# A change to a kernel

A Trainium2 kernel in Tile for eight cores. Each change is traced through the code before it is run; then its result is given, and at the end why.

## The inputs

From the reference program:

~~~python
D_MODEL = 1024
BATCH = 1
SEQ = 1024
DEPTH = 1
HEAD_DIM = 64
N_HEADS = D_MODEL // HEAD_DIM
N_HEADS_SB = N_HEADS // 2
N_HEADS_DIL = N_HEADS - N_HEADS_SB
D_SB = N_HEADS_SB * HEAD_DIM
D_DIL = N_HEADS_DIL * HEAD_DIM
D_IN = 3 * D_SB + 3 * D_DIL
D_FF = 2816
DILATED_PATTERNS = ((128, 1), (512, 4), (2048, 16))
BLOCK = 128
ROPE_THETA = 10000.0
RMS_EPS = 1e-6
HALF_STEP = 0.5
kernel_name = 'hybrid_stickbreak_dilated_macaron'
_drawn_inputs = setup_float32
def setup_float32(seed: int = 0) -> dict:
    key = jax.random.key(0)
    ks = jax.random.split(key, 16)
    def normal(k, shape, scale):
        return jax.random.normal(k, shape, jnp.float32) * scale
    def gain(k, shape):
        return 1.0 + 0.02 * jax.random.normal(k, shape, jnp.float32)
    dm, df = D_MODEL ** -0.5, D_FF ** -0.5
    return {
        'x': normal(ks[0], (BATCH, SEQ, D_MODEL), 1.0),
        'ffn1_norm': gain(ks[1], (DEPTH, D_MODEL)),
        'ffn1_w_gate': normal(ks[2], (DEPTH, D_MODEL, D_FF), dm),
        'ffn1_w_up': normal(ks[3], (DEPTH, D_MODEL, D_FF), dm),
        'ffn1_w_down': normal(ks[4], (DEPTH, D_FF, D_MODEL), df),
        'mix_norm': gain(ks[5], (DEPTH, D_MODEL)),
        'w_in': normal(ks[6], (DEPTH, D_MODEL, D_IN), dm),
        'sb_out_norm': gain(ks[7], (DEPTH, D_SB)),
        'dil_out_norm': gain(ks[8], (DEPTH, D_DIL)),
        'w_out': normal(ks[9], (DEPTH, D_MODEL, D_MODEL), dm),
        'ffn2_norm': gain(ks[10], (DEPTH, D_MODEL)),
        'ffn2_w_gate': normal(ks[11], (DEPTH, D_MODEL, D_FF), dm),
        'ffn2_w_up': normal(ks[12], (DEPTH, D_MODEL, D_FF), dm),
        'ffn2_w_down': normal(ks[13], (DEPTH, D_FF, D_MODEL), df),
        'final_norm': gain(ks[14], (D_MODEL,)),
    }
def setup_float32(seed=0):
    import zlib
    import numpy as np
    out = dict(_drawn_inputs(seed))
    spreads = {}
    factors = {'ffn1_norm': 5.052,
     'sb_out_norm': 5.703,
     'dil_out_norm': 5.956,
     'ffn2_norm': 8.0,
     'final_norm': 2.873}
    for name, (base, spread) in spreads.items():
        noise = np.random.default_rng([zlib.crc32(name.encode()), seed]).standard_normal(out[name].shape)
        drawn = base * np.exp(spread * noise) if base else spread * noise
        out[name] = jnp.asarray(drawn.astype(out[name].dtype))
    for name, factor in factors.items():
        out[name] = (out[name] * factor).astype(out[name].dtype)
    return out
def setup_inputs():
    return {k: jnp.asarray(v).astype(jnp.bfloat16) for k, v in setup_float32(0).items()}
~~~

## The kernel

This version passes the check below.

~~~python
import numpy as np
import ml_dtypes
import concourse.bass as bass
import concourse.tile as tile
from concourse import mybir
from concourse.libnrt import (
    PhysicalAddress,
    get_dma_mask_from_physical,
    logical_to_physical_core_id,
)
BF = mybir.dt.bfloat16
FP = mybir.dt.float16
F32 = mybir.dt.float32
I32 = mybir.dt.int32
ALU = mybir.AluOpType
ACT = mybir.ActivationFunctionType
AX = mybir.AxisListType
ENG = mybir.EngineType
GROUPS = [list(range(8))]
D, S, EPS = 1024, 1024, 1e-6
NK = 8
NM = 11
def input_shard_spec():
    return {
        "ffn1_w_gate": (None, None, "hbm"),
        "ffn1_w_up": (None, None, "hbm"),
        "ffn1_w_down": (None, "hbm", None),
        "ffn2_w_gate": (None, None, "hbm"),
        "ffn2_w_up": (None, None, "hbm"),
        "ffn2_w_down": (None, "hbm", None),
    }
def _tables():
    half = 32
    inv = 10000.0 ** (-np.arange(half, dtype=np.float64) / half)
    ang = np.arange(S, dtype=np.float64)[None, :] * inv[:, None]
    cos = np.concatenate([np.cos(ang)] * 2, 0)
    sin = np.concatenate([np.sin(ang)] * 2, 0)
    one = np.ones((64, S))
    cos = np.concatenate([one, cos], 0)
    sin = np.concatenate([0.0 * one, sin], 0)
    ql = np.arange(128)[:, None]
    u = np.arange(S)[None, :]
    d = 896 + ql - u
    c = ((d >= 0) & (d <= 128)).astype(int)
    c = c + ((d >= 0) & (d <= 512) & (d % 4 == 0)) + ((d >= 0) & (d % 16 == 0))
    lnc = np.where(c > 0, 8.0 * np.log(np.maximum(c, 1)), -1e30).astype(np.float32)
    kp = np.arange(128)[:, None]
    kk = np.arange(128)[None, :]
    fold = (kp % 64 == kk % 64).astype(np.float32) / 1024
    tri = -(kp >= kk).astype(np.float16)
    ones = -np.ones((128, 128), np.float16)
    big = (1024.0 * np.eye(128)).astype(np.float16)
    neg = np.where(kp >= kk, -60000.0, 0.0).astype(np.float16)
    perm = np.zeros((128, 128), np.float32)
    for a in range(32):
        perm[64 + a + 32, 64 + a] = -1.0
        perm[64 + a, 64 + a + 32] = 1.0
    blk = np.zeros((128, 128), np.float32)
    blk[:64, 0] = 1.0 / 512
    blk[64:, 1] = 1.0 / 512
    ident = np.eye(128, dtype=np.float32)
    h = np.concatenate([tri, ones, big, neg], 1)
    b = np.concatenate([ident, perm, blk], 1).astype(ml_dtypes.bfloat16)
    cs = np.concatenate([cos, sin], 1).astype(ml_dtypes.bfloat16)
    return h, b, cs, lnc, fold
def _route(arm, to_rank):
    rank = arm.logical % 8
    dst = logical_to_physical_core_id(arm.logical - rank + to_rank(rank), arm.node_id_4)
    mask = get_dma_mask_from_physical(int(arm) % 128, dst)
    return PhysicalAddress.from_phys(dst, node_id=arm.node_id_4), rank, mask
class Flag:
    def __init__(self):
        self.t = None
class Order:
    LAT = {"PE": 0.3, "ACT": 0.2, "DVE": 0.15, "POOL": 0.1}
    AGAIN = {"PE": 0.0, "ACT": 0.1, "DVE": 0.07, "POOL": 0.0}
    def __init__(self, slots):
        self.free = dict.fromkeys(self.LAT, 0.0)
        self.slots = {k: [0.0] * n for k, n in slots.items()}
        self.turn = dict.fromkeys(slots, 0)
        self.held = {k: [] for k in slots}
        self.tasks = []
        self.table = None
        self.now = 0.0
        self.cur = None
        self.mode = "F"
    @staticmethod
    def _mode(q):
        return q[3] if len(q) > 3 else "F"
    def spawn(self, gen, prio=5, at=None):
        t = {"g": gen, "r": self.now if at is None else at, "p": prio, "q": None, "end": 0.0}
        t["same"], t["eng"] = t["r"], None
        self.tasks.append(t)
        self._advance(t)
    def _advance(self, t):
        prev, self.cur = self.cur, t
        try:
            t["q"] = next(t["g"])
        except StopIteration:
            self.tasks.remove(t)
        self.cur = prev
    def set(self, flag, delay=0.0):
        flag.t = self.cur["r"] + delay
    def rel(self, tag):
        k = self.held[tag].pop(0)
        self.slots[tag][k] = self.cur["end"]
    def run(self):
        while self.tasks:
            moved = True
            while moved:
                moved = False
                for t in list(self.tasks):
                    if t not in self.tasks:
                        continue
                    q = t["q"]
                    if q[0] == "wait" and q[1].t is not None:
                        t["r"] = max(t["r"], q[1].t)
                        t["same"] = max(t["same"], q[1].t)
                        self._advance(t)
                        moved = True
            best = None
            for t in self.tasks:
                q = t["q"]
                if q[0] == "op":
                    st = max(t["same"] if q[1] == t["eng"] else t["r"], self.free[q[1]])
                    if q[1] == "ACT" and len(q) > 3 and q[3] != self.table:
                        st += 1.3
                elif q[0] == "acq":
                    k = self.turn[q[1]]
                    if self.slots[q[1]][k] is None:
                        continue
                    st = max(t["r"], self.slots[q[1]][k])
                else:
                    continue
                late = 0.12 * t["p"]
                if q[0] == "op" and q[1] == "PE" and self._mode(q) != self.mode:
                    late += 0.4
                key = (st + late, t["p"])
                if best is None or key < best[0]:
                    best = (key, st, t)
            assert best is not None, [t["q"] for t in self.tasks]
            _, st, t = best
            q = t["q"]
            if q[0] == "acq":
                k = self.turn[q[1]]
                self.slots_free = self.slots[q[1]][k]
                self.turn[q[1]] = (k + 1) % len(self.slots[q[1]])
                self.slots[q[1]][k] = None
                self.held[q[1]].append(k)
                t["r"] = max(t["r"], st)
                t["same"] = max(t["same"], self.slots_free)
            else:
                self.now = st
                e = st + q[2]
                self.free[q[1]] = e
                if q[1] == "PE":
                    if self._mode(q) != self.mode:
                        self.mode = self._mode(q)
                        self.free[q[1]] = e = e + 0.11
                elif len(q) > 3:
                    self.table = q[3]
                t["end"] = e
                t["r"] = e + self.LAT[q[1]]
                t["eng"], t["same"] = q[1], e + self.AGAIN[q[1]]
            self._advance(t)
def kernel(tc: tile.TileContext, ins: dict, outs: list) -> None:
    nc = tc.nc
    with (
        tc.sbuf_pool(name="const", bufs=1) as cp,
        tc.sbuf_pool(name="wts", bufs=1) as wp,
        tc.sbuf_pool(name="act", bufs=1) as ap,
        tc.psum_pool(name="ps", bufs=1) as ps,
    ):
        sh = {}
        for h in range(2):
            sh["rx1", h] = ap.tile([128, 512], BF, name=f"rx1_{h}")
            sh["rx3", h] = ap.tile([128, 512], BF, name=f"rx3_{h}")
            sh["xall", h] = ap.tile([128, 8, NK, 64], BF, name=f"xall_{h}")
            sh["oall", h] = ap.tile([128, 8, 64], BF, name=f"oall_{h}")
            sh["xa", h] = ap.tile([128, 2, NK, 64], BF, name=f"xa_{h}")
        with tc.collective(
            replica_groups=GROUPS, shared_outs=[t[:] for t in sh.values()], sems=12
        ) as cc:
            with tc.manual_schedule(
                engines={ENG.PE, ENG.Activation, ENG.DVE, ENG.Pool}
            ):
                _body(nc, tc, cc, ins, outs[0], cp, wp, ap, ps, sh)
def _body(nc, tc, cc, ins, out, cp, wp, ap, ps, sh):
    th, tb, tcs, tln, tfo = _tables()
    th_d = nc.inline_tensor(th, name="tab_h")
    tb_d = nc.inline_tensor(tb, name="tab_b")
    tcs_d = nc.inline_tensor(tcs, name="tab_cs")
    tln_d = nc.inline_tensor(tln, name="tab_ln")
    tfo_d = nc.inline_tensor(tfo, name="tab_fo")
    names = [(n, h) for n in ("rx1", "ag", "a2a", "x2", "rx3", "y") for h in range(2)]
    sem = dict(zip(names, cc.sems))
    pid = nc.sync.partition_id()
    oth = nc.s_assert_within(pid + 1 - (pid % 2) * 2, 0, 7)
    def hold(d, after):
        tc.add_manual_dep(
            d.ins, after.ins.name,
            mybir.DependencyInfo(mybir.DependencyClass.Sync, mybir.DependencyReason.DATA),
            reason="prefetch behind the exchange",
        )
    class Ffn:
        def __init__(self, pre):
            self.wg = wp.tile([128, NK, NM * 128], BF, name="wg", tag="wg")
            self.wu = wp.tile([128, NK, NM * 128], BF, name="wu", tag="wu")
            self.wd = wp.tile([128, NM, D], BF, name="wd", tag="wd")
            sg = ins[pre + "_w_gate"][0].rearrange("(k p) f -> p k f", p=128)
            su = ins[pre + "_w_up"][0].rearrange("(k p) f -> p k f", p=128)
            sd = ins[pre + "_w_down"][0].rearrange("(m p) d -> p m d", p=128)
            self.src = {"g": (self.wg, sg), "u": (self.wu, su), "d": (self.wd, sd)}
        def load(self, which, a, b, k0=0, k1=NK, eng=nc.sync):
            t, s = self.src[which]
            if which == "d":
                return eng.dma_start(out=t[:, a:b, :], in_=s[:, a:b, :])
            c = slice(a * 128, b * 128)
            return eng.dma_start(out=t[:, k0:k1, c], in_=s[:, k0:k1, c])
    xin = ins["x"][0]
    early = tc.sbuf_pool(name="early", bufs=1)
    pools = [early.__enter__()]
    xt = [pools[-1].tile([128, D], BF, name=f"xt{h}") for h in range(2)]
    def load_x(h):
        nc.sync.dma_start(out=xt[h][0:64, :], in_=xin[bass.ds(pid * 64 + h * 512, 64), :])
        nc.sync.dma_start(out=xt[h][64:128, :], in_=xin[bass.ds(oth * 64 + h * 512, 64), :])
    warm = cp.tile([128, 512], BF, name="warm")
    nc.vector.memset(warm[:], 0.0)
    dummy = cp.tile([128, 1], F32, name="dummy")
    nc.scalar.activation(dummy[:], warm[:, 0:1], ACT.Sqrt)
    f1 = Ffn("ffn1")
    load_x(0)
    tabb = cp.tile([128, 384], BF, name="tabb")
    nc.scalar.dma_start(out=tabb[:], in_=tb_d[:, :])
    ident, perm, blk = tabb[:, 0:128], tabb[:, 128:256], tabb[:, 256:258]
    graw1 = cp.tile([8, 128], BF, name="graw1")
    nc.scalar.dma_start(out=graw1[:], in_=ins["ffn1_norm"][0, :].rearrange("(k p) -> k p", p=128))
    f1.load("g", 0, 2, 0, 4, nc.scalar)
    load_x(1)
    f1.load("g", 0, 2, 4, 8)
    f1.load("u", 0, 2)
    f1.load("g", 2, 4)
    f1.load("u", 2, 4)
    graw = cp.tile([8, 128], BF, name="graw")
    for nm, c0 in (("sb_out_norm", 0), ("dil_out_norm", 64)):
        nc.sync.dma_start(
            out=graw[:, c0 : c0 + 64], in_=ins[nm][0, :].rearrange("(k p) -> k p", p=64)
        )
    for a, b in ((4, 6), (6, 8), (8, 11)):
        f1.load("g", a, b)
        f1.load("u", a, b)
    for a, b in ((0, 4), (4, 8), (8, 11)):
        f1.load("d", a, b)
    xp = []
    for h in range(2):
        t = ap.tile([128, 512], BF, name=f"xp{h}")
        for c in range(2):
            nc.sync.dma_start(
                out=t[64 * c : 64 * c + 64, :],
                in_=xin[bass.ds(pid * 64 + h * 512, 64), c * 512 : c * 512 + 512],
            )
        xp.append(t)
    wide = {}
    def wide_gain(nm, src):
        t = cp.tile([128, 512], BF, name="g_" + nm)
        for c in range(2):
            nc.sync.dma_start(
                out=t[64 * c : 64 * c + 64, :],
                in_=src[c * 512 : c * 512 + 512].unsqueeze(0).to_broadcast([64, 512]),
            )
        wide[nm] = t
    wide_gain("mix", ins["mix_norm"][0])
    fold = cp.tile([128, 128], F32, name="fold")
    nc.sync.dma_start(out=fold[:], in_=tfo_d[:, :])
    win = cp.tile([128, NK, 384], BF, name="win")
    win_src = ins["w_in"][0].rearrange("(k p) f -> p k f", p=128)
    for slot, grp in enumerate((0, 3, 1, 4, 2, 5)):
        nc.sync.dma_start(
            out=win[:, :, slot * 64 : slot * 64 + 64],
            in_=win_src[:, :, bass.ds(pid * 64 + grp * 512, 64)],
        )
    gain = cp.tile([128, 16], F32, name="gain")
    epst = cp.tile([128, 1], F32, name="epst")
    nc.gpsimd.memset(epst[:], EPS)
    nhalf = cp.tile([128, 1], F32, name="nhalf")
    nc.gpsimd.memset(nhalf[:], -0.5)
    qscale = cp.tile([128, 1], F32, name="qscale")
    nc.gpsimd.memset(qscale[0:64, :], 0.125)
    nc.gpsimd.memset(qscale[64:128, :], 1.0)
    first_half = (-2, 2)
    SLOTS = dict(g=2, u=2, c=2, o=1, e=1)
    od = Order(SLOTS | dict(w=4, p=2, pT=2))
    def pst(shape, dtype, name, tag):
        return ps.tile(shape, dtype, name=name, tag=tag, bufs=SLOTS[tag])
    def wt(shape, dtype, name, bufs=1):
        return ap.tile(shape, dtype, name=name, tag=name, bufs=bufs)
    def lt(shape, dtype, name, bufs=1):
        return pools[-1].tile(shape, dtype, name=name, tag=name, bufs=bufs)
    def flags(*names):
        return {(n, h): Flag() for n in names for h in range(2)}
    fl = flags(
        "xT", "hT", "hT2", "rx1", "own1", "xall", "q", "k", "v", "sps", "oall", "xa", "rx3", "own3"
    )
    def op(e, us, table=None):
        return ("op", e, us) if table is None else ("op", e, us, table)
    def wait(f):
        return ("wait", f)
    def acq(tag):
        return ("acq", tag)
    def act(cols):
        return 0.06 + cols * 0.00084
    def rstd(ss, n, name, tag=None):
        y = wt(list(ss.shape), F32, "y" + name)
        v = wt(list(ss.shape), F32, "v" + name)
        yield op("DVE", 0.07)
        nc.vector.tensor_scalar(v[:], ss, EPS, None, op0=ALU.add)
        yield op("POOL", 0.35 + 0.16 * ss.shape[1])
        nc.gpsimd.tensor_tensor(
            y[:], v[:], nhalf[:].to_broadcast(list(ss.shape)), op=ALU.pow
        )
        if tag:
            od.rel(tag)
        return y
    def rstd_act(ss, n, name, tag=None):
        y = wt(list(ss.shape), F32, "y" + name)
        yield op("ACT", 0.2, "sqrt")
        nc.scalar.activation(y[:], ss, ACT.Sqrt, scale=1.0 if tag else 1.0 / n, bias=epst[:])
        if tag:
            od.rel(tag)
        yield op("DVE", 0.07)
        nc.vector.reciprocal(y[:], y[:])
        return y
    def gate_up(f, rhs, hT, a, b, fast, tags, done, prio):
        c = b - a
        yield acq(tags[0])
        pg = pst([128, 4, 128], F32, "pg", tags[0])
        yield acq(tags[1])
        pu = pst([128, 4, 128], F32, "pu", tags[1])
        mid = Flag()
        for w, p in ((f.wg, pg), (f.wu, pu)):
            for m in range(c):
                yield op("PE", 0.53)
                for k in range(NK):
                    nc.tensor.matmul(
                        p[:, m, :], w[:, k, (a + m) * 128 : (a + m + 1) * 128], rhs(k),
                        start=(k == 0), stop=(k == NK - 1),
                    )
            if p is pg:
                od.set(mid)
        full = Flag()
        od.set(full)
        def evict():
            sg = wt([128, 4, 128], F32, "sg", bufs=2)
            yield wait(mid)
            if fast:
                yield op("ACT", act(c * 128), "silu")
                nc.scalar.activation(sg[:, :c, :], pg[:, :c, :], ACT.Silu)
                od.rel(tags[0])
                yield wait(full)
                yield op("DVE", 0.07 + c * 0.1)
                nc.vector.tensor_tensor(hT[:, a:b, :], sg[:, :c, :], pu[:, :c, :], op=ALU.mult)
                od.rel(tags[1])
            else:
                yield op("ACT", act(c * 128), "exp")
                nc.scalar.activation(sg[:, :c, :], pg[:, :c, :], ACT.Tanh, scale=0.5)
                yield op("DVE", 0.07 + c * 0.133)
                nc.vector.scalar_tensor_tensor(
                    sg[:, :c, :], sg[:, :c, :], 1.0, pg[:, :c, :], op0=ALU.add, op1=ALU.mult
                )
                od.rel(tags[0])
                yield wait(full)
                yield op("DVE", 0.07 + c * 0.133)
                nc.vector.tensor_tensor(hT[:, a:b, :], sg[:, :c, :], pu[:, :c, :], op=ALU.mult)
                od.rel(tags[1])
            if done is not None:
                od.set(done)
        od.spawn(evict(), prio, at=mid.t)
    last_down = [None]
    def down(f, hT, own):
        t0 = 0 if own else 64
        yield acq("c")
        po = pst([128, 512], F32, "pdn", "c")
        for m in range(NM):
            yield op("PE", 0.268, "C")
            for c in range(2):
                last_down[0] = nc.tensor.matmul(
                    po[64 * c : 64 * c + 64, :], hT[:, m, t0 : t0 + 64],
                    f.wd[:, m, c * 512 : c * 512 + 512], start=(m == 0), stop=(m == NM - 1),
                )
        return po
    def to_peer(dst, src, sm):
        inc = None
        for arm in tc.SwitchCoreId([ENG.Pool], n=128):
            pa, rank, mask = _route(arm, lambda r: r ^ 1)
            cc.remote_dma(
                dst, src, remote_sem=sm, pid=pa.pnc, routing_id=pa.rid, dma_engine_mask=mask
            )
            inc = mask.bit_count()
        cc.wait_inc(sm, inc, acquire=[dst])
    def send_partner(po, rx, sm, factor, flag):
        tx = wt([128, 512], BF, "tx")
        yield op("ACT", act(512))
        nc.scalar.activation(tx[:], po[:], ACT.Copy, scale=factor)
        od.rel("c")
        yield op("POOL", 1.0)
        to_peer(rx[:], tx[:], sm)
        od.set(flag, 1.0)
    def norm_of(x, name, by_act=False):
        ss = wt([128, 1], F32, "ss" + name)
        junk = wt([128, 512], BF, "junk")
        yield op("ACT", act(512) + 0.1)
        nc.scalar.activation(junk[:], x[:], ACT.Square, accum_out=ss[:])
        yield acq("e")
        pf = pst([128, 1], F32, "pf", "e")
        yield op("PE", 0.15)
        nc.tensor.matmul(pf[:], fold[:], ss[:], start=True, stop=True)
        return (yield from (rstd_act if by_act else rstd)(pf[:], D, name, "e"))
    def transposed(x, r, dst, g):
        xn = []
        for b in range(2):
            cols = slice(256 * b, 256 * b + 256)
            xn.append(wt([128, 256], BF, f"xn{b}"))
            yield op("DVE", 0.33)
            nc.vector.scalar_tensor_tensor(
                xn[b][:], x[:, cols], r[:], g[:, cols], op0=ALU.mult, op1=ALU.mult
            )
        yield acq("e")
        pt = pst([128, 4, 128], BF, "ptx", "e")
        for b in range(2):
            yield op("PE", 0.13)
            for c in range(2):
                nc.tensor.transpose(
                    pt[:, 2 * b + c, :], xn[b][:, c * 128 : c * 128 + 128], ident
                )
        to = dst.rearrange("p (H c) t -> p c H t", H=2)
        src = pt[:].rearrange("p c (H t) -> p c H t", H=2)
        other = Flag()
        def second():
            yield op("DVE", 0.2)
            nc.vector.tensor_copy(to[:, 2:4], src[:, 2:4])
            od.set(other)
        od.spawn(second(), -8, at=od.cur["r"])
        yield op("ACT", act(256))
        nc.scalar.copy(to[:, 0:2], src[:, 0:2])
        yield wait(other)
        od.rel("e")
    pwm = pst([128, 512], F32, "pwm", "o")
    for i in range(22):
        nc.tensor.matmul(pwm[:], warm[:, 0:128], warm[:], start=True, stop=True)
    def gains_in(src, c0, n):
        yield acq("e")
        gp = pst([128, 32], BF, "gp", "e")
        yield op("PE", 0.1)
        nc.tensor.transpose(gp[:, :n], src[:], ident[:n, :n])
        yield op("DVE", 0.1)
        nc.vector.tensor_copy(gain[:, c0 : c0 + n], gp[:, :n])
        od.rel("e")
    xT = [lt([128, NK, 128], BF, f"xT{h}") for h in range(2)]
    def first_norm(h):
        ss = wt([128, 2], F32, f"ss0{h}")
        s1 = wt([128, 1], F32, f"s10{h}")
        junk = wt([128, 512], BF, "junk")
        junkv = lt([128, 512], BF, "junkv", bufs=2)
        sq = Flag()
        def on_act():
            yield op("ACT", act(512) + 0.1)
            nc.scalar.activation(junk[:], xt[h][:, 0:512], ACT.Square, accum_out=ss[:, 0:1])
            od.set(sq)
        od.spawn(on_act(), h)
        yield op("DVE", 0.6)
        nc.vector.scalar_tensor_tensor(
            junkv[:], xt[h][:, 512:], 1.0, xt[h][:, 512:], op0=ALU.mult, op1=ALU.mult,
            accum_out=ss[:, 1:2],
        )
        yield wait(sq)
        yield op("DVE", 0.07)
        nc.vector.tensor_tensor(s1[:], ss[:, 0:1], ss[:, 1:2], op=ALU.add)
        r = yield from rstd_act(s1[:], D, f"a{h}")
        xn = lt([128, D], BF, "xn0", bufs=2)
        def half(c, done):
            cols = slice(512 * c, 512 * c + 512)
            yield op("DVE", 0.27)
            nc.vector.tensor_scalar(xn[:, cols], xt[h][:, cols], r[:], None, op0=ALU.mult)
            yield acq("c")
            pt = pst([128, 4, 128], BF, "pt0", "c")
            yield op("PE", 0.27)
            for k in range(4):
                nc.tensor.transpose(
                    pt[:, k, :], xn[:, (4 * c + k) * 128 : (4 * c + k + 1) * 128], ident
                )
            if c == 0:
                yield op("DVE", 0.6)
                nc.vector.tensor_tensor(
                    xT[h][:, 0:4, :], pt[:],
                    gain[:, 0:4].unsqueeze(2).to_broadcast([128, 4, 128]), op=ALU.mult,
                )
            else:
                yield op("ACT", 1.0)
                for k in range(4):
                    nc.scalar.activation(
                        xT[h][:, 4 + k, :], pt[:, k, :], ACT.Copy, scale=gain[:, 4 + k : 5 + k]
                    )
            od.rel("c")
            od.set(done)
        od.spawn(half(1, fl["xT", h]), h, at=od.cur["r"])
        yield from half(0, Flag())
    hT = [wt([128, NM, 128], BF, f"hT{h}") for h in range(2)]
    xr = [wt([128, 512], F32, f"xr_{h}") for h in range(2)]
    xnT = [wt([128, NK, 64], BF, f"xnT{h}") for h in range(2)]
    def finish_residual(h, po, src, rx, fac):
        base = wt([128, 512], F32, "base")
        yield op("DVE", 0.6)
        nc.vector.tensor_tensor(base[:], src[:], rx[:], op=ALU.add)
        yield op("DVE", 0.6)
        nc.vector.scalar_tensor_tensor(
            xr[h][:], po[:], fac, base[:], op0=ALU.mult, op1=ALU.add
        )
        od.rel("c")
    def first_chain(h, po):
        yield wait(fl["rx1", h])
        yield from finish_residual(h, po, xp[h], sh["rx1", h], 0.5)
        r = yield from norm_of(xr[h], f"m{h}")
        yield from transposed(xr[h], r, xnT[h][:], wide["mix"])
        yield op("POOL", 4.0)
        cc.remote_dma_broadcast_einops(
            sh["xall", h][:], xnT[h][:], remote_sem=sem["ag", h], repeat="R p k t -> S p R k t"
        )
        cc.wait_inc(sem["ag", h], 16, acquire=[sh["xall", h][:]])
        od.set(fl["xall", h], 1.0)
    late = {}
    def late_tables():
        tabh = cp.tile([128, 512], FP, name="tabh")
        ds = [nc.sync.dma_start(out=tabh[:], in_=th_d[:, :])]
        cs = cp.tile([128, 2 * S], BF, name="cs")
        ds.append(nc.sync.dma_start(out=cs[:], in_=tcs_d[:, :]))
        lnc = cp.tile([128, S], F32, name="lnc")
        ds.append(nc.sync.dma_start(out=lnc[:], in_=tln_d[:, :]))
        for d in ds:
            hold(d, last_down[0])
        late.update(tabh=tabh, cs=cs, lnc=lnc)
    def ffn1():
        def G(h, a, b, done=None):
            yield from gate_up(
                f1, lambda k: xT[h][:, k, :], hT[h], a, b, True, "gu", done, 4
            )
        def D(h):
            po = yield from down(f1, hT[h], False)
            od.spawn(send_partner(po, sh["rx1", h], sem["rx1", h], 0.5, fl["rx1", h]), -10,
                     at=od.cur["r"])
            po = yield from down(f1, hT[h], True)
            od.set(fl["own1", h])
            od.spawn(first_chain(h, po), -10, at=od.cur["r"])
        yield wait(fl["xT", 0])
        yield from G(0, 0, 2)
        yield wait(fl["xT", 1])
        yield from G(1, 0, 2)
        yield from G(0, 2, 4)
        yield from G(1, 2, 4)
        yield from G(0, 4, 8)
        yield from G(1, 4, 8)
        yield from G(0, 8, 11, fl["hT", 0])
        yield wait(fl["hT", 0])
        yield from D(0)
        late_tables()
        yield from G(1, 8, 11, fl["hT", 1])
        yield wait(fl["hT", 1])
        yield from D(1)
    f2 = None
    qT, kT, v, raw = [], [], [], {}
    mixer = tc.sbuf_pool(name="mixer", bufs=1)
    def open_mixer():
        early.__exit__(None, None, None)
        pools.append(mixer.__enter__())
        qT.extend(lt([128, 512], BF, f"qT{h}") for h in range(2))
        kT.append(lt([128, S], BF, "kT"))
        v.append(lt([128, 8, 128], BF, "v"))
    todo = []
    def prefetch_start():
        nonlocal f2
        f2 = Ffn("ffn2")
        wout = cp.tile([128, NK, D], BF, name="wout")
        wo = ins["w_out"][0].rearrange("(h r p) d -> r h p d", h=2, p=64)
        late["wout"] = wout
        cuts = ((0, 2), (2, 4), (4, 6), (6, 8), (8, 11))
        todo.extend((q,) for q in range(8))
        todo.extend((w, a, b, k, k + 4) for a, b in cuts for w in "gu" for k in (0, 4))
        todo.extend(("d", a, a + 1) for a in range(NM))
        late["wo"] = wo
    def prefetch(n, after):
        after = [after] * 3
        for _ in range(min(n, len(todo))):
            piece = todo.pop(0)
            if len(piece) > 1:
                d = f2.load(*piece)
            else:
                d = nc.sync.dma_start(
                    out=late["wout"][:, piece[0], :], in_=late["wo"][piece[0]]
                )
            hold(d, after[0])
            after = after[1:] + [d]
    def load_fgain():
        wide_gain("final", ins["final_norm"])
    scaled = Flag()
    def scale_wout():
        for q in range(8):
            w = late["wout"][:, q, :]
            if q % 2:
                yield op("DVE", 0.36)
                nc.vector.tensor_scalar(w, w, gain[:, 8 + q : 9 + q], None, op0=ALU.mult)
            else:
                yield op("ACT", act(1024))
                nc.scalar.activation(w, w, ACT.Copy, scale=gain[:, 8 + q : 9 + q])
        od.set(scaled)
    def rope(h, which, p):
        r_ = lt([128, 512], BF, "raw", bufs=2)
        yield op("ACT", act(512))
        nc.scalar.activation(
            r_[:], p[:], ACT.Copy, scale=qscale[:] if which == 0 else 1.0
        )
        od.rel("c")
        dst = qT[h][:] if which == 0 else kT[0][:, h * 512 : h * 512 + 512]
        yield acq("c")
        p = pst([128, 512], F32, "prp", "c")
        yield op("PE", 0.27)
        nc.tensor.matmul(p[:], perm, r_[:], start=True, stop=True)
        t1 = lt([128, 512], BF, "t1")
        t2 = lt([128, 512], BF, "t2")
        cs = late["cs"]
        yield op("DVE", 0.34)
        nc.vector.tensor_tensor(t1[:], r_[:], cs[:, h * 512 : h * 512 + 512], op=ALU.mult)
        yield op("DVE", 0.6)
        nc.vector.tensor_tensor(
            t2[:], p[:], cs[:, S + h * 512 : S + h * 512 + 512], op=ALU.mult
        )
        od.rel("c")
        yield op("DVE", 0.34)
        nc.vector.tensor_tensor(dst, t1[:], t2[:], op=ALU.add)
        od.set(fl["qk"[which], h])
    def v_rows(h, p):
        vT = lt([128, 512], BF, "vT", bufs=2)
        yield op("ACT", act(512))
        nc.scalar.activation(vT[:], p[:], ACT.Copy)
        od.rel("c")
        yield acq("e")
        pt = pst([128, 4, 128], BF, "pvt", "e")
        yield op("PE", 0.27)
        for t in range(4):
            nc.tensor.transpose(pt[:, t, :], vT[:, t * 128 : t * 128 + 128], ident)
        yield op("DVE", 0.34)
        nc.vector.tensor_copy(v[0][:, 4 * h : 4 * h + 4, :], pt[:])
        od.rel("e")
        od.set(fl["v", h])
    def qkv(h):
        yield wait(fl["xall", h])
        yield wait(fl["own1", 1])
        for which in range(3):
            yield acq("c")
            if h == 0 and which == 0:
                open_mixer()
            p = pst([128, 512], F32, "pqk", "c")
            first = None
            for k in range(NK):
                yield op("PE", 0.263)
                mm = nc.tensor.matmul(
                    p[:], win[:, k, 128 * which : 128 * which + 128], sh["xall", h][:, :, k, :],
                    start=(k == 0), stop=(k == NK - 1),
                )
                first = first or mm
            if which == 0:
                if h == 0:
                    prefetch_start()
                    prefetch(8, first)
                    wide_gain("ffn2", ins["ffn2_norm"][0])
                    prefetch(2, first)
                    od.spawn(scale_wout(), 0, at=od.cur["r"] + 5)
                else:
                    prefetch(len(todo), first)
                    load_fgain()
            od.spawn(rope(h, which, p) if which < 2 else v_rows(h, p), first_half[h], at=od.cur["r"])
    def sb_z(h, i):
        o = max(0, 128 * i - 512 * h)
        pz = pst([128, 512], F32, "pz", "u")
        nc.tensor.matmul(
            pz[:, o:], kT[0][0:64, 128 * i : 128 * i + 128], qT[h][0:64, o:],
            start=True, stop=True,
        )
        return pz, o
    def sb_mask(h, i, pz, o):
        if i >= 4 * h:
            nc.tensor.matmul(
                pz[:, o : o + 128], late["tabh"][:, 256:384], late["tabh"][:, 384:512],
                start=False, stop=False, skip_group_check=True,
            )
    sp, run, zms, pTs, ws = {}, {}, {}, {}, {}
    fr = {(h, i): Flag() for h in range(2) for i in range(8)}
    fs = {(h, i): Flag() for h in range(2) for i in range(8)}
    fw = {(h, i): Flag() for h in range(2) for i in range(8)}
    used = {i: Flag() for i in range(4)}
    read = {j: Flag() for j in range(4)}
    fz = [Flag() for _ in range(8)]
    fp = [Flag() for _ in range(8)]
    def softplus(h, i, pz, o):
        t = lt([128, 512], FP, f"sp{i}")
        sp[h, i] = t
        yield op("ACT", act(512 - o), "sp")
        nc.scalar.activation(t[:, o:], pz[:, o:], ACT.Softplus)
        od.rel("u")
        od.set(fs[h, i])
        if i == 0:
            od.set(fl["sps", h])
    def runs(h):
        last = 4 * h + 3
        od.set(fr[h, last])
        for i in range(last - 1, -1, -1):
            yield wait(fs[h, i + 1])
            on = max(0, 128 * (i + 1) - 512 * h)
            if i == last - 1:
                run[h, i] = (sp[h, last], on)
                od.set(fr[h, i])
                continue
            if h == 1 and i < 4:
                yield wait(used[i])
            rt = lt([128, 512], FP, f"run{i}")
            prev, po_ = run[h, i + 1]
            yield op("DVE", 0.07 + (512 - po_) * 0.00052)
            nc.vector.tensor_tensor(
                rt[:, po_:], sp[h, i + 1][:, po_:], prev[:, po_:], op=ALU.add
            )
            if on < po_:
                yield op("DVE", 0.1)
                nc.vector.tensor_copy(rt[:, on:po_], sp[h, i + 1][:, on:po_])
            run[h, i] = (rt, on)
            od.set(fr[h, i])
    def dl_max(h, j, piece, pd, c0, c1):
        if piece == 0:
            zms[j] = (
                lt([128, 128 * (j % 4 + 5)], F32, f"zm{j % 4}"),
                lt([128, 2], F32, f"m{j % 4}"),
                lt([128, 1], F32, f"mm{j % 4}"),
            )
        zm, m, mm = zms[j]
        l0 = (7 - j) * 128
        yield op("DVE", 0.07 + (c1 - c0) * 0.00104)
        nc.vector.tensor_tensor_reduce(
            zm[:, c0:c1], pd[:, : c1 - c0], late["lnc"][:, l0 + c0 : l0 + c1],
            1.0, -3.0e38, ALU.add, ALU.max, m[:, piece : piece + 1],
        )
        od.rel("g")
        if c1 == 128 * (j + 1):
            if piece == 1:
                yield op("DVE", 0.07)
                nc.vector.tensor_tensor(m[:, 0:1], m[:, 0:1], m[:, 1:2], op=ALU.max)
            yield op("DVE", 0.07)
            nc.vector.tensor_scalar(mm[:], m[:, 0:1], -0.125, None, op0=ALU.mult)
            od.set(fz[j])
    def scores(h):
        yield wait(fl["q", h])
        yield wait(fl["k", h])
        od.spawn(runs(h), first_half[h] - 1, at=od.cur["r"])
        last = 4 * h + 3
        for s in range(last + 1):
            i = last - s
            j, piece = (s, 0) if h == 0 else (4 + s // 2, s % 2)
            if h == 1 and i < 4:
                yield wait(used[i])
            if h == 1 and piece == 0:
                yield wait(read[j - 4])
            yield acq("u")
            yield acq("g")
            c0, c1 = 512 * piece, min(128 * (j + 1), 512 * piece + 512)
            w = 512 - max(0, 128 * i - 512 * h)
            yield op("PE", max(w, c1 - c0) * 0.00052, "R")
            pz, o = sb_z(h, i)
            pd = pst([128, 512], F32, "pd", "g")
            q0 = 128 * j - 512 * h
            nc.tensor.matmul(
                pd[:, : c1 - c0], qT[h][64:128, q0 : q0 + 128], kT[0][64:128, c0:c1],
                start=True, stop=True,
            )
            sb_mask(h, i, pz, o)
            od.spawn(softplus(h, i, pz, o), first_half[h] - 1, at=od.cur["r"])
            od.spawn(dl_max(h, j, piece, pd, c0, c1), first_half[h] - 1, at=od.cur["r"])
        for j in range(4 * h, 4 * h + 4):
            od.spawn(dl_row(h, j), first_half[h])
        od.spawn(sb_rows(h), first_half[h])
        od.spawn(values(h), first_half[h])
    def dl_row(h, j):
        yield wait(fl["sps", h])
        yield wait(fz[j])
        yield acq("p")
        n = 128 * (j + 1)
        zm, _, mm = zms[j]
        p = lt([128, S], BF, "p", bufs=2)
        den = lt([128, 1], F32, "den", bufs=4)
        yield op("ACT", act(n) + 0.2, "exp")
        nc.scalar.activation(
            p[:, :n], zm[:, :n], ACT.Exp, bias=mm[:], scale=0.125, accum_out=den[:]
        )
        if h == 0:
            od.set(read[j])
        yield op("DVE", 0.07)
        nc.vector.reciprocal(den[:], den[:])
        yield op("DVE", 0.07 + n * 0.0003)
        nc.vector.tensor_scalar(p[:, :n], p[:, :n], den[:], None, op0=ALU.mult)
        yield acq("c")
        pt = pst([128, 8, 128], BF, "ptd", "c")
        yield op("PE", 0.066 * (j + 1) + 0.05)
        for i in range(j + 1):
            nc.tensor.transpose(pt[:, i, :], p[:, i * 128 : i * 128 + 128], ident)
        od.rel("p")
        yield acq("pT")
        pT = lt([128, 8, 128], BF, "pT", bufs=2)
        yield op("DVE", 0.07 + n * 0.00052)
        nc.vector.tensor_copy(pT[:, : j + 1, :], pt[:, : j + 1, :])
        od.rel("c")
        pTs[j] = pT
        od.set(fp[j])
    def sb_rows(h):
        yield wait(fl["sps", h])
        for i in range(4 * h + 4):
            yield wait(fr[h, i])
            yield acq("w")
            yield acq("u")
            o = max(0, 128 * i - 512 * h)
            yield op("PE", (512 - o) * 0.00155 + 0.11, "R")
            pz, o = sb_z(h, i)
            sb_mask(h, i, pz, o)
            nc.tensor.matmul(
                pz[:, o:], late["tabh"][:, 0:128], sp[h, i][:, o:], start=False, stop=False,
                skip_group_check=True,
            )
            if (h, i) in run:
                rt, on = run[h, i]
                nc.tensor.matmul(
                    pz[:, on:], late["tabh"][:, 128:256], rt[:, on:], start=False, stop=False,
                    skip_group_check=True,
                )
            if h == 0:
                od.set(used[i])
            od.spawn(sb_exp(h, i, pz, o), first_half[h] - 1, at=od.cur["r"])
            if i >= 3:
                yield wait(fw[h, i - 3])
    def sb_exp(h, i, pz, o):
        w = lt([128, 512], BF, "w", bufs=4)
        yield op("ACT", act(512 - o), "exp")
        nc.scalar.activation(w[:, o:], pz[:, o:], ACT.Exp)
        od.rel("u")
        ws[h, i] = (w, o)
        od.set(fw[h, i])
    def values(h):
        yield wait(fl["v", h])
        yield acq("o")
        po = pst([128, 512], F32, "po", "o")
        n = 1 + h
        for s in range(4):
            sb = range(n * s, n * s + n)
            j = 4 * h + s
            for i in sb:
                yield wait(fw[h, i])
            yield wait(fp[j])
            a, b = [], []
            for i in sb:
                w, o = ws[h, i]
                a.append((po[0:64, o:], v[0][:, i, 0:64], w[:, o:], i == 0, i == 0, i > 0))
            q0 = 128 * s
            for i in range(j + 1):
                b.append(
                    (po[64:128, q0 : q0 + 128], v[0][:, i, 64:128], pTs[j][:, i, :],
                     i == 0, i == j, False)
                )
            yield op("PE", max(0.27 * n, 0.066 * (j + 1)), "C")
            while a or b:
                for x, c in ((a, 1), (b, 4)):
                    for _ in range(c):
                        if x:
                            o_, l_, r_, s_, e_, c_ = x.pop(0)
                            nc.tensor.matmul(o_, l_, r_, start=s_, stop=e_, skip_group_check=c_)
            for _ in sb:
                od.rel("w")
            od.rel("pT")
        oT = lt([128, 512], BF, "oT")
        other = Flag()
        def second():
            yield op("DVE", 0.34)
            nc.vector.tensor_copy(oT[:, 256:], po[:, 256:])
            od.set(other)
        od.spawn(second(), 0, at=od.cur["r"])
        yield op("ACT", act(256))
        nc.scalar.activation(oT[:, 0:256], po[:, 0:256], ACT.Copy)
        yield wait(other)
        od.rel("o")
        yield op("POOL", 1.2)
        cc.remote_dma_broadcast_einops(
            sh["oall", h][:], oT[:].rearrange("p (s t) -> p s t", s=8),
            remote_sem=sem["a2a", h], rearrange="R p S t -> S p R t",
        )
        cc.wait_inc(sem["a2a", h], 16, acquire=[sh["oall", h][:]])
        od.set(fl["oall", h], 1.2)
    def out_proj(h):
        yield wait(fl["oall", h])
        oall, xa = sh["oall", h], sh["xa", h]
        sq = wt([128, 8, 64], BF, "sq")
        rs = {}
        ready = Flag()
        def scales():
            yield op("DVE", 0.34)
            nc.vector.tensor_tensor(sq[:], oall[:], oall[:], op=ALU.mult)
            yield acq("c")
            pss = pst([128, 2], F32, "pss", "c")
            yield op("PE", 0.3, "C")
            for q in range(8):
                for c in range(2):
                    nc.tensor.matmul(
                        pss[64 * c : 64 * c + 64, :], sq[:, q, :], blk, start=(q == 0),
                        stop=(q == 7),
                    )
            rs["y"] = yield from rstd(pss[:], 512, "o", "c")
            od.set(ready)
        od.spawn(scales(), -16, at=od.cur["r"])
        yield wait(scaled)
        yield acq("e")
        yield acq("o")
        pw = (pst([128, 512], F32, "pwe", "e"), pst([128, 512], F32, "pwo", "o"))
        for q in range(8):
            yield op("PE", 0.268, "Q")
            for b in range(2):
                rows = slice(64 * b, 64 * b + 64)
                for c in range(2):
                    nc.tensor.matmul(
                        pw[b][64 * c : 64 * c + 64, :], oall[rows, q, :],
                        late["wout"][rows, q, c * 512 : c * 512 + 512], start=(q == 0),
                        stop=(q == 7),
                    )
        yield wait(ready)
        for b in range(2):
            yield op("DVE", 0.6)
            nc.vector.scalar_tensor_tensor(
                xr[h][:], pw[b][:], rs["y"][:, b : b + 1], xr[h][:], op0=ALU.mult, op1=ALU.add
            )
            od.rel("eo"[b])
        r = yield from norm_of(xr[h], "f")
        yield from transposed(xr[h], r, xa[:, 0], wide["ffn2"])
        yield op("POOL", 1.0)
        to_peer(xa[:, 1], xa[:, 0], sem["x2", h])
        od.set(fl["xa", h], 1.0)
    yalls = [sh["xall", h][:].rearrange("p r k t -> p r (k t)") for h in range(2)]
    yo = [wt([128, 512], BF, f"yo{h}") for h in range(2)]
    def to_first(h):
        yall = yalls[h]
        sm = sem["y", h]
        for arm in tc.SwitchCoreId([ENG.Pool], n=128):
            pa, rank, mask = _route(arm, lambda r: 0)
            cc.remote_dma(
                yall[:, rank, :], yo[h][:], remote_sem=sm, pid=pa.pnc, routing_id=pa.rid,
                dma_engine_mask=mask,
            )
            if rank == 0:
                base = arm.logical
                total = sum(
                    get_dma_mask_from_physical(
                        logical_to_physical_core_id(base + q, arm.node_id_4), int(arm) % 128
                    ).bit_count()
                    for q in range(8)
                )
                cc.wait_inc(sm, total, acquire=[yall[:, :, :]])
    def final(h, po):
        yield wait(fl["rx3", h])
        yield from finish_residual(h, po, xr[h], sh["rx3", h], 0.25)
        r = yield from norm_of(xr[h], "y", h == 1)
        yield op("DVE", 0.6)
        nc.vector.scalar_tensor_tensor(
            yo[h][:], xr[h][:], r[:], wide["final"][:], op0=ALU.mult, op1=ALU.mult
        )
        yield op("POOL", 1.2)
        to_first(h)
        for c in range(2):
            if h == 1 and c == 1:
                yield op("ACT", 0.1)
            (nc.sync, nc.scalar if h == 1 else nc.sync)[c].dma_start(
                out=out[0, h * 512 : h * 512 + 512, c * 512 : c * 512 + 512].rearrange(
                    "(r t) f -> t r f", t=64
                ),
                in_=yalls[h][64 * c : 64 * c + 64, :, :],
            )
    def ffn2():
        tags = {0: "gg", 1: "gu"}
        for h in range(2):
            yield wait(fl["xa", h])
            for a, b in ((0, 4), (4, 8), (8, 11)):
                yield from gate_up(
                    f2, lambda k: sh["xa", h][:, :, k, :], hT[h], a, b, False, tags[h],
                    fl["hT2", h] if b == NM else None, 4,
                )
            if h == 1:
                yield op("ACT", 0.05, "sqrt")
                nc.scalar.activation(dummy[:], epst[:], ACT.Sqrt)
            yield wait(fl["hT2", h])
            po = yield from down(f2, hT[h], False)
            od.spawn(send_partner(po, sh["rx3", h], sem["rx3", h], 0.25, fl["rx3", h]), 0,
                     at=od.cur["r"])
            po = yield from down(f2, hT[h], True)
            od.spawn(final(h, po), 0, at=od.cur["r"])
    od.table = "sqrt"
    od.free.update(PE=7.0, ACT=4.0, DVE=2.0)
    od.spawn(gains_in(graw1, 0, 8), 0, at=4.0)
    od.spawn(gains_in(graw, 8, 8), 0, at=22.0)
    od.spawn(first_norm(0), 0, at=5.1)
    od.spawn(first_norm(1), 1, at=6.3)
    od.spawn(ffn1(), 4)
    for h in range(2):
        od.spawn(qkv(h), first_half[h] + 1)
        od.spawn(scores(h), first_half[h])
        od.spawn(out_proj(h), -9)
    od.spawn(ffn2(), 6)
    od.run()
    mixer.__exit__(None, None, None)
~~~

## The check

Each version is built for the chip and then run in the instruction-level simulator with its race detector on. The run must end, and the outputs must be finite and agree with the reference within bounds. A version can fail by a data race, a semaphore race, a deadlock, NaN or inf, wrong values, a read of memory that it has not written, or a refusal by the build. The simulator fills memory that was never written with NaN and refuses most reads of bytes that still belong to an earlier tile. Tile gives a tile its slot at its first write; tiles of one tag take their slots in the order in which the code first writes them, while other ready work may be reordered; a deadlock over slots is found when the kernel is built. The race detector takes semaphore waits and drains, with what follows from them, as order. Queue order serves between TensorE's matmuls and transposes, except in the row-tile case below; on another engine it does not order a compute instruction's write after an earlier compute instruction's read, whatever the distance. It also counts as data races, when nothing orders them, two engines on one PSUM bank and 32-partition quadrant, reads included; two matmuls from different row tiles of one tiling mode into one bank and quadrant; and two Pool instructions in which different Q7 cores both read or both write the same 16 partitions, the cores being counted from each operand's start partition. A wait on an engine's compute instruction covers its earlier compute instructions. Most reads of SBUF or PSUM bytes last written under another tensor's name are refused, padding included.

## Change 1, to the kernel above

~~~diff
--- before.py
+++ after.py
@@ -73,6 +73,7 @@
         self.t = None
 class Order:
     LAT = {"PE": 0.3, "ACT": 0.2, "DVE": 0.15, "POOL": 0.1}
+    WINDOW = 0.3
     AGAIN = {"PE": 0.0, "ACT": 0.1, "DVE": 0.07, "POOL": 0.0}
     def __init__(self, slots):
         self.free = dict.fromkeys(self.LAT, 0.0)
@@ -118,13 +119,16 @@
                         t["same"] = max(t["same"], q[1].t)
                         self._advance(t)
                         moved = True
-            best = None
+            ready = []
             for t in self.tasks:
                 q = t["q"]
+                rank = t["p"]
                 if q[0] == "op":
                     st = max(t["same"] if q[1] == t["eng"] else t["r"], self.free[q[1]])
                     if q[1] == "ACT" and len(q) > 3 and q[3] != self.table:
                         st += 1.3
+                    if q[1] == "PE" and self._mode(q) != self.mode:
+                        rank += 3
                 elif q[0] == "acq":
                     k = self.turn[q[1]]
                     if self.slots[q[1]][k] is None:
@@ -132,14 +136,13 @@
                     st = max(t["r"], self.slots[q[1]][k])
                 else:
                     continue
-                late = 0.12 * t["p"]
-                if q[0] == "op" and q[1] == "PE" and self._mode(q) != self.mode:
-                    late += 0.4
-                key = (st + late, t["p"])
-                if best is None or key < best[0]:
-                    best = (key, st, t)
-            assert best is not None, [t["q"] for t in self.tasks]
-            _, st, t = best
+                ready.append((st, rank, t, q[1]))
+            assert ready, [t["q"] for t in self.tasks]
+            first = min(ready, key=lambda c: c[0])
+            st, _, t, _ = min(
+                (c for c in ready if c[3] == first[3] and c[0] <= first[0] + self.WINDOW),
+                key=lambda c: (c[1], c[0]),
+            )
             q = t["q"]
             if q[0] == "acq":
                 k = self.turn[q[1]]
@@ -600,6 +603,9 @@
             after = after[1:] + [d]
     def load_fgain():
         wide_gain("final", ins["final_norm"])
+    def preload():
+        yield op("ACT", 0.1, "sp")
+        nc.scalar.activation(dummy[:], epst[:], ACT.Softplus)
     scaled = Flag()
     def scale_wout():
         for q in range(8):
@@ -668,6 +674,7 @@
                 first = first or mm
             if which == 0:
                 if h == 0:
+                    od.spawn(preload(), 9, at=od.cur["r"])
                     prefetch_start()
                     prefetch(8, first)
                     wide_gain("ffn2", ins["ffn2_norm"][0])
~~~

### Trace

1. Hunks in order.
 - `WINDOW = 0.3` is a host-side constant.
 - `run()`: the single key `st + late` becomes a list `ready`; the earliest start picks an engine or tag, then the lowest `rank` within 0.3 wins, then the lowest `st`. A PE mode change adds 3 to rank. This alters the emission order on PE, ACT, DVE and Pool, and so the first-write order of every tag.
 - `preload()` adds one ACT instruction writing `dummy` [128,1] F32 from `epst`.
 - `qkv`: the preload is spawned once, at h=0, which=0, priority 9.

2. Is the selection valid Python? `ready` holds `(st, rank, t, q[1])`; both `min` calls use a key, so dicts are never compared. Engine names and tags such as "c" and "g" are distinct strings. The first candidate always satisfies its own filter, so the second `min` is never empty. `_` is only a throwaway name.

3. Preload operands. `epst` is written by `nc.gpsimd.memset(epst[:], EPS)` before `od.run()`. `dummy` is written by ACT at the start, here, and in `ffn2`; nothing reads it. Softplus of 1e-6 is finite, and SBUF to SBUF on ACT is legal. Neighbours: the rope copy has no table, and `softplus` wants the same "sp" table. Closed.

4. What does order put at risk? Tile tracks dependencies from emission order, so a read emitted before its write is one danger, and a one-buffer tag interleaved on one queue is another. The read side is run first.
 - `gain[:, 0:8]`: `gains_in` is ready on PE at 7.0. `first_norm(0)`: DVE 5.1–5.7, sum near 5.8, ACT at 6.02, reciprocal at 6.42 (rank 0 now beats `first_norm(1)` at 6.3), half 0 scales 6.56–6.83, PE ready 6.98, so both start at 7.0 with rank 0. `gains_in` stands earlier in the list and goes first: 7.0–7.1, DVE ready 7.4. Half 0's multiply is ready about 7.67. If `first_norm(1)` takes DVE 7.1–7.7, both then start at 7.7 and list order again gives `gains_in`. Half 1's ACT read is near 7.94. The write precedes.
 - `gain[:, 8:16]` is spawned at 22; `scale_wout` follows the end of ffn1, past 40. Priority 0 beats ffn1's 4.

5. Pool change: `open_mixer()` closes `early` after `yield wait(fl["own1", 1])`, which is set after the last `down` of ffn1. All gate matmuls reading `xT` are emitted by then, on any ordering. f2 tiles on tags `wg`, `wu`, `wd` come after it too.

6. Could `ffn2` read weights before `prefetch(len(todo), first)` is emitted? That needs `xa` of half 0, which needs attention, the exchange and projection of half 0. `qkv(1)` starts about 11 after ffn1's end E and its first group closes near E+13; `xa` is far later. Not reached.

7. Could `dl_max` piece 1 precede piece 0? `zms[j]` is set when piece 0 is spawned, since a generator advances to its first yield. Equal rank; piece 0 has the earlier or equal `st`, and ties go to list order. So `m[:, 0:1]` is written before the max.

8. Reused `sp{i}`, `run{i}`, `zm`: the writers wait on `used[i]` and `read[j - 4]`. `used[0]` is set after `yield wait(fr[h, i])` for i=0, hence after all of `runs(0)`. These flags bind emission whatever the ranks.

9. PSUM tags: apart from `pwm`, written before `od.run()`, each first write follows an `acq`, and `rel` follows the emission of the last reader, so live tiles never exceed `SLOTS`. `sg` has 2 buffers: a third gate group must acquire "u", released only after an earlier group's last `sg` read. For "gg" one group exists at a time.

10. Cycle of acquires? `out_proj(0)` holds "o" and needs `scales` to get "c"; `dl_row` 6 and 7 may hold both "c" while waiting for "pT"; `values(1)` frees "pT" but needs "o". `values(1)` is spawned together with those rows and takes "o" at once if free. If `out_proj(0)` took it earlier, `scales` asks for "c" about 0.5 later at priority -16, before rows 4 and 5 have filled "pT". Rows go in order j=4, 5, 6, 7 by equal rank and list position, so "pT" goes to the rows `values` wants first.

11. One-buffer tags without acquire: `base`, `tx`, `xn0`, `xn1` belong to chains of the two halves, separated by about 9 in ffn1 and by whole halves later. `junk` is never read. `t1` and `t2` are the tight ones: `t1`, `t2` and the add all run on DVE, so another rope's `t1` between them would wait for an add behind it.

12. Rope, half 0. q ends at E+2.1; ACT to E+2.89; PE about E+3.15–3.42; DVE ready E+3.72. `first_chain(1)` has its two 0.33 scalings near E+3.78 and, at rank -10, takes DVE until E+4.51. Then `t1` to 4.85, `t2` 4.92–5.52. Rope k: its matmuls end near E+4.47, ACT 4.77–5.26 (preload ran near 4.2), "c" at 5.46 ahead of v by rank, PE to 5.73, DVE ready 6.03. The q add starts at 5.59, or about 5.72 behind `second`; it starts before 6.03 and is picked by `st`. No interleave, with a margin of about 0.3.

13. Rope, half 1: q ends near E+13 and k about 2 later, both at rank 2 among row work of rank -2. If "c" were withheld from q for about 2 and then two slots came at once, k's `t1` could fall in between. The printed numbers give no such long holding for certain: `dl_row(0)` tiles are short, n ≤ 512. This remains a possibility, not shown.

14. Cross-core: every core emits the same Pool order, so sends and waits match; counts are untouched. Overwriting `xall` with y still follows the exchange that depends on `qkv(h)` reads.

15. Weighing: no step reached a certain fault. The riskiest access is the rope's one-buffer `t1`, kept apart for half 0 by the add's earlier `st` at equal rank; a slot deadlock there is the main alternative. The forecast is a pass.

Verdict before the run: it passes the check (chance of passing: 70 in 100).

### Result

The version deadlocked.

~~~text
concourse.bass_interp.DeadlockException: Deadlock detected!
Tile t1_1162 (needed by I-1168, InstTensorTensor from kernel.py::636) is waiting for a slot of tag 't1' (without tag= or offset=, a tile's tag is its name) of pool 'mixer' (bufs=1); all of that tag's slots are held by t1_1139.
If the tiles on a line above must be live at the same time, raise bufs= for their tag or give some of them another tag.
Core 0, ins I-1170, InstTensorTensor from kernel.py::643 deadlocked waiting for instruction I-1168, InstTensorTensor from kernel.py::636 to start in instruction I-1170
Core 0, ins I-1172, InstTensorTensor from kernel.py::638 deadlocked waiting for instruction I-1170, InstTensorTensor from kernel.py::643 to start in instruction I-1172
Core 0, ins I-1177, InstTensorTensor from kernel.py::643 deadlocked waiting for instruction I-1168, InstTensorTensor from kernel.py::636 to complete in instruction I-1177
Core 0, ins I-1177, InstTensorTensor from kernel.py::643 deadlocked waiting for instruction I-1172, InstTensorTensor from kernel.py::638 to complete in instruction I-1177
Core 0, ins I-1182, InstMatmult from kernel.py::690 deadlocked waiting for instruction I-1177, InstTensorTensor from kernel.py::643 to complete in instruction I-1182
Core 0, ins I-1182, InstMatmult from kernel.py::690 deadlocked waiting for instruction I-1170, InstTensorTensor from kernel.py::643 to complete in instruction I-1182
Core 0, ins I-1184, InstMatmult from kernel.py::783 deadlocked waiting for instruction I-1177, InstTensorTensor from kernel.py::643 to complete in instruction I-1184
Core 0, ins I-1184, InstMatmult from kernel.py::783 deadlocked waiting for instruction I-1170, InstTensorTensor from kernel.py::643 to complete in instruction I-1184
Core 0, ins I-1184, InstMatmult from kernel.py::783 deadlocked waiting for instruction I-1182, InstMatmult from kernel.py::690 to start in instruction I-1184
Core 0, ins I-1185, InstMatmult from kernel.py::69
~~~

## Trying a fix

Steps 11 to 13 named this fault: t1_1139 is the earlier rope's tile, held until its add, I-1170 at line 643. The later rope's t1 multiply, I-1168 at line 636, precedes that add on DVE. Step 12 missed the 0.07 of AGAIN.

~~~diff
--- before.py
+++ after.py
@@ -630,6 +630,6 @@
         yield op("PE", 0.27)
         nc.tensor.matmul(p[:], perm, r_[:], start=True, stop=True)
-        t1 = lt([128, 512], BF, "t1")
-        t2 = lt([128, 512], BF, "t2")
+        t1 = lt([128, 512], BF, "t1", bufs=2)
+        t2 = lt([128, 512], BF, "t2", bufs=2)
         cs = late["cs"]
         yield op("DVE", 0.34)
~~~

Two slots each let the q and k ropes of one half interleave in any order, as raw already does; ropes of different halves lie about 10 apart. The emission order is untouched. The cost is 2 KiB per partition, on roughly 181 KiB counted against about 208 usable. The remaining risk is a later slot cycle or race under the new ordering, hidden so far by this deadlock; a pass is the likelier result. Chance of passing: 77 in 100.

The patched version was refused by the build.

~~~text
ValueError: Not enough space for pool "mixer" with 54.375 kb per partition, max_allocated=0 in MemoryType.SB. There was 52.78125 kb per partition left
Pool allocated at kernel.py:576
~~~

### A second try, on top of the first

The first try's cause is not refuted: the patch fell short on space, because the refusal came before any order could be tested. Pool "mixer" at line 576 asks for 54.375 kb with 52.78125 left. The second slots of t1 and t2, [128, 512] BF, added 1 kb each; without them it asks for 52.375 and fits, with about 0.4 to spare, so not even one extra slot does. Unless space is freed elsewhere, the repair must keep one slot and stop the interleaving. At equal rank the change picks the lowest start: after t2 ends at e, the add may start at e + 0.07, while a waiting rope's multiply may start at e. The gap after t1 is alike. An acquired "t" slot, taken before the t1 multiply and released after the add, makes the later rope wait and lets other work in between.

~~~diff
--- before.py
+++ after.py
@@ -293,5 +293,5 @@
     first_half = (-2, 2)
     SLOTS = dict(g=2, u=2, c=2, o=1, e=1)
-    od = Order(SLOTS | dict(w=4, p=2, pT=2))
+    od = Order(SLOTS | dict(w=4, p=2, pT=2, t=1))
     def pst(shape, dtype, name, tag):
         return ps.tile(shape, dtype, name=name, tag=tag, bufs=SLOTS[tag])
@@ -630,7 +630,8 @@
         yield op("PE", 0.27)
         nc.tensor.matmul(p[:], perm, r_[:], start=True, stop=True)
-        t1 = lt([128, 512], BF, "t1", bufs=2)
-        t2 = lt([128, 512], BF, "t2", bufs=2)
+        t1 = lt([128, 512], BF, "t1")
+        t2 = lt([128, 512], BF, "t2")
         cs = late["cs"]
+        yield acq("t")
         yield op("DVE", 0.34)
         nc.vector.tensor_tensor(t1[:], r_[:], cs[:, h * 512 : h * 512 + 512], op=ALU.mult)
@@ -642,4 +643,5 @@
         yield op("DVE", 0.34)
         nc.vector.tensor_tensor(dst, t1[:], t2[:], op=ALU.add)
+        od.rel("t")
         od.set(fl["qk"[which], h])
     def v_rows(h, p):
~~~

Space returns to the 52.375 kb that built before. With one "t" slot, a rope's first multiply is emitted only after the previous rope's add, so both one-buffer tags free in queue order. The holder needs only DVE while it holds "t", so no cycle of acquires arises. A waiting rope keeps its "c" slot slightly longer, which may move later work. A further slot cycle or race of the new ordering could still show. Chance of passing: 77 in 100.

The patched version passed the check.

The run confirms that one guarded slot removes the deadlock and fits; the patched version was not run on a chip. It cures the fault, giving up interleaved ropes on DVE. "roughly 181 KiB counted against about 208 usable" misled: "mixer" had 52.78125 kb, so 0.40625 was spare. "Step 12 missed the 0.07" is false: its 4.92 and 5.59 include it. `base` in `finish_residual` has the same unguarded pattern.

## Why change 1 failed

On an engine that `tc.manual_schedule` lists, so that it issues in the order written, a one-buffer tag whose last reader sits on its writers' queue needs the last read emitted before the next first write. Within `WINDOW`, `run()` takes the lowest rank, then the lowest start. Two ropes of one half have equal rank, so the 0.07 of `AGAIN` lets a waiting multiply go ahead of an add. The old key makes the same choice at equal priority. Before the change only the timing of its emission order kept the second rope from being ready by then.

On a chip. The build stops while the instructions are being ordered, so no program exists and nothing reaches a chip.

The trace in hindsight. Step 11 stated the failing mechanism. Steps 12 and 13 then let it go. Step 12 closed half 0 on a hand schedule with about 0.3 of margin, saying the add "is picked by `st`". That tie-break protects nothing: `key=lambda c: (c[1], c[0])` equally picks the other rope's `t1` if it is ready when `t2` ends. Step 12 counted the 0.07 before the add but did not treat it as an opening. Step 13 saw that a `t1` could fall in between in half 1, left it as "a possibility, not shown", and did not run the `c` slots and vector queue there. The messages show that half 0 failed: I-1184 at line 783 waits for both adds, which the first matmul there does only in half 0, so step 12's "No interleave" is wrong.

Step 15 then took the start order as what keeps the buffers apart. The printed code showed how weak that is: `lt([128, 512], BF, "t1")` has one buffer and no `acq`, unlike `p` and `pT`, while the change rewrote the only thing that orders its users. Rope's matmul slots come from `c`, which has two, so two ropes can be in flight.

To carry over. When a change alters the rule that orders instruction emission, look for every tag that more concurrent tasks can use at once than it has buffers. Check whether a later tile's first write can be emitted ahead of the last use of the tile whose slot it needs, on the same engine, or ahead of work that this last use waits for. A `yield` between the first write and the last use makes room for that. Require something that fixes the order: an acquire and release, a flag, no `yield` in between, or enough buffers where they fit. A margin in estimated microseconds does not close it.
